# A change to a kernel

A Trainium2 kernel in raw Bass. Each change is traced through the code before it is run; then its result is given, and at the end why.

## The inputs

From the reference program:

~~~python
D_MODEL = 2048
BATCH = 1
SEQ = 256
DEPTH = 2
HEAD_DIM = 128
N_HEADS = D_MODEL // HEAD_DIM
N_SB_HEADS = N_HEADS // 2
N_FOX_HEADS = N_HEADS - N_SB_HEADS
Q_BLOCK = 128
POOL_WINDOWS = (2, 4, 8, 16)
N_POOL_GROUPS = len(POOL_WINDOWS)
POOL_GROUP = D_MODEL // N_POOL_GROUPS
D_FF = ((int(8 * D_MODEL / 3) + 255) // 256) * 256
CONV_WIDTH = 3
N_MOD = 6
EPS = 1e-6
N_ATTN_LAYERS = (DEPTH + 1) // 2
N_POOL_LAYERS = DEPTH // 2
kernel_name = "stickbreak_fox_pool_convffn_adaln"
_drawn_inputs = setup_inputs
def setup_inputs(seed: int = 0) -> dict:
    key = jax.random.key(seed)
    ks = jax.random.split(key, 16)
    n = jax.random.normal
    D, F2 = D_MODEL, 2 * D_FF
    return {
        "x": n(ks[0], (BATCH, SEQ, D), jnp.float32),
        "c": n(ks[1], (BATCH, D), jnp.float32),
        "w_mod": n(ks[2], (DEPTH, D, N_MOD * D), jnp.float32) * (0.5 * D ** -0.5),
        "b_mod": n(ks[3], (DEPTH, N_MOD * D), jnp.float32) * 0.02,
        "norm_gain": 1.0 + 0.1 * n(ks[4], (DEPTH, 2, D), jnp.float32),
        "w_attn_in": n(ks[5], (N_ATTN_LAYERS, D, 3 * D + N_FOX_HEADS), jnp.float32) * D ** -0.5,
        "b_forget": jax.random.uniform(ks[6], (N_ATTN_LAYERS, N_FOX_HEADS), jnp.float32, 1.0, 4.0),
        "w_attn_out": n(ks[7], (N_ATTN_LAYERS, D, D), jnp.float32) * D ** -0.5,
        "w_pool": n(ks[8], (N_POOL_LAYERS, N_POOL_GROUPS, POOL_GROUP, POOL_GROUP), jnp.float32) * POOL_GROUP ** -0.5,
        "pool_scale": 1.0 + 0.1 * n(ks[9], (N_POOL_LAYERS, D), jnp.float32),
        "w_up": n(ks[10], (DEPTH, D, F2), jnp.float32) * D ** -0.5,
        "conv_w": n(ks[11], (DEPTH, CONV_WIDTH, F2), jnp.float32) * CONV_WIDTH ** -0.5,
        "conv_b": n(ks[12], (DEPTH, F2), jnp.float32) * 0.02,
        "w_down": n(ks[13], (DEPTH, D_FF, D), jnp.float32) * D_FF ** -0.5,
        "final_gain": 1.0 + 0.1 * n(ks[14], (D,), jnp.float32),
    }
def setup_inputs(seed=0):
    import zlib
    import numpy as np
    out = dict(_drawn_inputs(seed))
    spreads = {}
    factors = {'conv_b': 7.199}
    for name, (base, spread) in spreads.items():
        noise = np.random.default_rng([zlib.crc32(name.encode()), seed]).standard_normal(out[name].shape)
        drawn = base * np.exp(spread * noise) if base else spread * noise
        out[name] = __import__('jax').numpy.asarray(drawn.astype(out[name].dtype))
    for name, factor in factors.items():
        out[name] = (out[name] * factor).astype(out[name].dtype)
    return out
~~~

## The kernel

This version passes the check below. Parts that the changes do not touch are left out, as marked.

~~~python
from contextlib import ExitStack
import concourse.bass as bass
from concourse import mybir
ALU = mybir.AluOpType
ACT = mybir.ActivationFunctionType
F32 = mybir.dt.float32
F32R = mybir.dt.float32r
AX_X = mybir.AxisListType.X
P = 128
NEG = -1.0e30
EPS = 1e-6
ds = bass.ds
def decoder_trunk(nc, x, c, w_mod, b_mod, norm_gain, w_attn_in, b_forget, w_attn_out, w_pool,
                  pool_scale, w_up, conv_w, conv_b, w_down, final_gain, out):
    _, SEQ, D = x.shape
    LAYERS = w_mod.shape[0]
# ... lines 17 to 21 left out
    KT = D // P
# ... lines 23 to 41 left out
    CHUNKS = w_mod.shape[2] // 512
    SH1, SC1, G1, SH2, SC2, G2 = [16 * n for n in range(6)]
    with ExitStack() as ctx:
        def sb(name, shape, dt=F32):
            return ctx.enter_context(nc.sbuf_tensor(name, shape, dt))
        def sem(name):
            return ctx.enter_context(nc.semaphore(name))
# ... lines 49 to 61 left out
        macc = sb("macc", [P, 2, 2, 512])
        prm = sb("prm", [P, 11 * P])
        mods = sb("mods", [P, LAYERS * 96])
        amul = sb("amul", [P, 2 * LAYERS, KT])
        gps = sb("gps", [P, KT])
        cond = sb("cond", [P, KT])
# ... lines 68 to 72 left out
        ones = sb("ones", [P, P])
# ... lines 74 to 87 left out
        ps = ctx.enter_context(nc.psum_tensor("ps", [P, 8, 512], F32))
        xnT = work[:, 0:4096].rearrange("p (k t) -> p k t", k=KT)
# ... lines 90 to 113 left out
        def mod_slot(c_all, j):
            if isinstance(c_all, int) and c_all < 2 and j >= 4:
                return early[:, 4 * c_all + j - 4]
            if extra(c_all, j):
                if j == 7:
                    return pmat[:, 0:3, :].rearrange("p g n -> p (g n)")[:, 0:1024].rearrange("p (k n) -> p k n", k=2)
                return work[:, 1024 * (j - 1):1024 * j].rearrange("p (k n) -> p k n", k=2)
            return mraw[:, j % 4]
# ... lines 122 to 149 left out
        early_landed = [sem(f"early_landed{n}") for n in range(8)]
        extra_landed = [sem(f"extra_landed{n}") for n in range(3)]
        consts = sem("consts")
        c_t = sem("c_transposed")
        prm_t = sem("prm_transposed")
        prm_ready = sem("prm_ready")
        x_t = sem("x_transposed")
        x_copied = sem("x_copied")
        cond_s = sem("cond_silu")
# ... lines 159 to 164 left out
        mod_acc = sem("mod_acc")
        mod_added = sem("mod_added")
        mod_red = sem("mod_reduced")
        mod_ready = sem("mod_ready")
# ... lines 169 to 171 left out
        xn0_ready = sem("xn0_ready")
# ... lines 173 to 214 left out
        for hg in range(4):
# ... lines 216 to 218 left out
            elif hg < 3:
# ... lines 220 to 222 left out
            for n in range(4):
                for kind, at in (("z", a[n]), ("c", b[n]), ("o", o[n])):
                    SCHED.setdefault(base + at, []).append((kind, 4 * hg + n))
# ... lines 226 to 229 left out
        for pos in sorted(SCHED):
# ... lines 231 to 233 left out
        def att_bank(key):
            return ps[:, 4 + ALLOC[key] % 3, 0:384]
        def out_bank(n):
            return ps[:, 4 if n in (13, 15) else 7, 0:256]
# ... lines 238 to 251 left out
        def split_at(q, j):
            u = 4 * q + j
            if isinstance(u, int) and u < START:
# ... lines 255 to 257 left out
        def slots_used(q, j, h):
            u = 4 * q + j
            if isinstance(u, int) and u < START:
                n = 3 * (u // 6) + u % 6 - 5
                return None if n < 0 else 2 * (6 * (n // 3) + 3 + n % 3) + h + 1
            return 8 * q + 2 * j + h - 3
        OUT_UNITS = [(0, 0), (0, 1), (0, 2), (1, 0), (1, 1), (1, 2), (0, 3), (1, 3)] + \
# ... lines 265 to 270 stand in the diff
        COST_F = {"z": (1.9, 1.55), "c": (0.45, 0.33), "o": (0.35, 0.65)}
        FREE = {}
        for pos in range(POS0, 59):
            own = 6.9 if pos < 21 else 5.6
            own -= (1.4 if pos < START else 0.0) + (2.45 if pos > 18 else 0.0)
            for kind, n in SCHED.get(pos, []):
                own += (COST if n < NSB else COST_F)[kind][1] - (COST if n < NSB else COST_F)[kind][0]
# ... lines 278 to 281 left out
        share, room = 10.28 * (CH_MLP - 8) / sum(FREE.values()), 0.01
        for pos in range(POS0, 59):
# ... lines 284 to 291 left out
        for pos in range(POS0, 64):
            for ch, j in mod_at(pos):
                if j == 7:
                    MOD_SUM[next(at for at in (pos + 2, pos + 1, *range(pos + 3, 64)) if at not in MOD_SUM and
                                 not any(k == "o" and n not in (13, 15) for k, n in SCHED.get(at, [])))] = ch
# ... lines 297 to 299 left out
        def o_before(pos):
            return sum(1 for q in SCHED if q < pos for s in SCHED[q] if s[0] == "o")
        MODS = {pos: 8 + sum(1 for p in range(pos) if mod_sum_at(p) is not None) for pos in range(64)}
# ... lines 303 to 310 left out
        share, spent, room = sum(WORK) / sum(STEPS[:124]), 0.0, 0.01
# ... lines 312 to 323 left out
        C_IDENT, C_ONES = 2, 3
        C_MASKS = C_ONES + 6 + 2 + 6
        C_POOL = C_MASKS + sum(1 + (2 << gr) - 1 + 4 + 2 for gr in range(4))
        block = ctx.enter_context(nc.Block())
        @block.sync
        def _(sp):
            def rows(v):
                return v.rearrange("(r p) -> r p", p=P)
            sp.dma_start(prow[0:KT, 0:P], rows(c[0])).then_inc(s_c, 16)
            sp.dma_start(x_tok[:, :, :], x[0].rearrange("(a p) n -> p a n", p=P)).then_inc(s_x, 16)
            sp.dma_start(prow[PSC:PSC + KT, 0:P], rows(pool_scale[0])).then_inc(s_prm, 16)
            sp.dma_start(prow[FGAIN:FGAIN + KT, 0:P], rows(final_gain)).then_inc(s_prm, 16)
            sp.dma_start(prow[GAIN:GAIN + 64, 0:P],
                         norm_gain.rearrange("l a (r p) -> (l a r) p", p=P)).then_inc(s_prm, 16)
            for l in range(LAYERS):
                sp.dma_start(prow[0:96, (1 + l) * P:(2 + l) * P], rows(b_mod[l])).then_inc(s_prm, 16)
                for i in range(3):
                    sp.dma_start(prow[0:FT2, CWcol(l, i):CWcol(l, i) + P], rows(conv_w[l, i])).then_inc(s_prm, 16)
# ... lines 342 to 348 stand in the diff
                    u = 4 * q + j - 4
                    if u == 2:
                        sp.wait_ge(mod_acc, 50)
                    if u % 6 >= 3:
                        sp.wait_ge(lo_ready, split_at(u // 4, u % 4)[0] + 2)
                    else:
                        sp.wait_ge(sub_used, 2 * u + 2)
                else:
                    sp.wait_ge(lo_ready, 8 * q + 2 * j - 6 - H0)
                sp.dma_start(raw[:, j % 4, :].rearrange("p (k n) -> p k n", k=UNIT_K),
                             src.rearrange("(k p) n -> p k n", p=P)).then_inc(raw_landed[j % 4], 16)
            for pos in range(48):
                if pos == 4:
                    with nc.allow_non_contiguous_dma("the eight forget columns, the bias on every partition"):
                        sp.dma_start(wf[:, :, :], w_attn_in[0, :, 3 * D:3 * D + NF]
                                     .rearrange("(k p) n -> p k n", p=P)).then_inc(s_wf, 16)
                        sp.dma_start(bfb[:, :], b_forget[0:1, :].to_broadcast([P, NF])).then_inc(s_wf, 16)
# ... lines 366 to 371 left out
            for l in range(LAYERS):
# ... lines 373 to 376 left out
                def gate_bias_row():
                    sp.dma_start(grow_mlp, b_mod[l:l + 1, 5 * D:6 * D].to_broadcast([P, D])).then_inc(gate_bias, 16)
                if l == 0:
                    sp.wait_ge(o_lo, NH)
                    gate_bias_row()
                for g0, n in BLOCKS:
# ... lines 383 to 386 left out
                    if own:
                        sp.wait_ge(pool_res, 8)
                        gate_bias_row()
                    with sp.Fori(own, n) as i:
                        for half in range(2):
                            for ks in range(4):
                                load(q + 2 * i + half, ks,
                                     w_up[l, 512 * ks:512 * ks + 512, ds(half * FF + 512 * g0 + 512 * i, 512)])
                    q += 2 * n
                    if n == 4:
                        with sp.Fori(0, 4) as i:
                            for ks in range(4):
                                load(q + i, ks, w_down[l, 512 * (g0 + ks):512 * (g0 + ks) + 512, ds(512 * i, 512)])
# ... lines 400 to 407 left out
            for b in range(8):
                k0, a = 4 * (b // 2), b % 2
                sp.wait_ge(y_ready, b + 1)
                sp.dma_start(out[0, a * P:(a + 1) * P, k0 * P:(k0 + 4) * P],
                             o_tok[:, a, k0 * P:(k0 + 4) * P]).then_inc(s_out, 16)
            sp.wait_ge(s_out, 16 * 8)
        @block.gpsimd
        def _(pool):
            steps = [0]
            def const(ins):
                ins.then_inc(consts, 1)
                steps[0] += 1
            def select(t, cmp, fill, base, cm, step):
                pool.wait_ge(consts, steps[0])
# ... lines 422 to 426 left out
            def early_piece(c_all, c_l, j):
# ... lines 428 to 432 left out
                else:
                    pool.wait_ge(mod_acc, 14 * c_all + 2 * j - 14)
                land(0, c_l, j, mod_slot(2, j), extra_landed[j - 5] if j >= 5 else mod_landed[j])
            def piece(l, c_all, c_l, j):
                if j < 4:
                    if not (isinstance(c_all, int) and c_all == 0):
                        pool.wait_ge(mod_acc, 14 * c_all + 2 * j - 6)
                elif j == 4:
                    pool.wait_ge(mod_first, 2 * c_all + 2)
                else:
                    pool.wait_ge(mod_acc, 14 * c_all + 2 * j - 8)
# ... lines 444 to 448 left out
            def first_piece(c_all, j):
                if c_all and j == 0:
                    pool.wait_ge(mod_first, 2 * c_all)
                elif c_all and j < 4:
                    pool.wait_ge(mod_acc, 14 * c_all + 2 * j - 14)
# ... lines 454 to 486 left out
            def pool_matrix(gr, part):
                w = 2 << gr
                if part == 0:
                    const(pool.memset(pmat[:, gr, :], 1.0 / w))
                    for t in range(w - 1):
                        pool.wait_ge(consts, steps[0])
# ... lines 493 to 497 left out
                else:
                    for c0 in (0, 256):
                        pool.wait_ge(consts, steps[0])
# ... lines 501 to 512 left out
        def _(pe):
            mm = nc.tensor.matmul
            def sub(q, j, h, k, last_half, first, act_hi, act_lo, g2):
# ... lines 516 to 518 left out
                for kk in range(2):
                    for t in range(4):
# ... lines 521 to 526 left out
                        i = mm(o, wl, ah, start=False, stop=last_half and kk == 1, skip_group_check=True)
                i.then_inc(sub_used, 1)
            def unit(q, j, k0, first, last, act_hi, act_lo, g2, h_need=None, sum_of=None):
                for h in range(2):
                    if h_need is not None:
                        pe.wait_ge(hlo_ready, h_need + k0 + 2 * h + 2)
                    if h and sum_of is not None:
                        mod_sum(*sum_of)
                    sub(q, j, h, k0 + 2 * h, last and h == 1, first and h == 0, act_hi, act_lo, g2)
            def unit_tok(q, j, k0, first, last, act_hi, act_lo, g2, h_need=None):
                for h in range(2):
# ... lines 538 to 542 left out
                    for kk in range(2):
                        k = k0 + 2 * h + kk
                        for a in range(QT):
                            o = ps[:, 2 * g2 + a, :]
                            ah, al = (w[:, k, a * P:(a + 1) * P] for w in (act_hi, act_lo))
                            st = first and h == 0 and kk == 0
                            sp_ = last and h == 1 and kk == 1
                            mm(o, ah, w_hi[:, s, kk, :], start=st, stop=False)
                            mm(o, ah, w_lo[:, s, kk, :], start=False, stop=False)
                            i = mm(o, al, w_hi[:, s, kk, :], start=False, stop=sp_)
                    i.then_inc(sub_used, 1)
            def unit_raw(pos):
# ... lines 555 to 557 left out
                for kk in range(UNIT_K):
                    k = 4 * ks + kk
                    pe.wait_ge(t_ready, k + 1)
                    st, sp_ = part_first(pos) and kk == 0, part_last(pos) and kk == 3
                    w = raw[:, j, UNIT_N * kk:UNIT_N * kk + UNIT_N]
                    if kind == "v":
                        for a in range(QT):
                            i = mm(ps[:, 2 * slot + a, :], xnT[:, k, a * P:(a + 1) * P], w, start=st, stop=sp_)
                    else:
                        for t in range(4):
                            i = mm(bank_tile(slot, t), w[:, t * P:(t + 1) * P], xnT[:, k, :],
                                   start=st and t % 2 == 0, stop=sp_, skip_group_check=True)
                    if kk % 2:
                        i.then_inc(sub_used, 1)
            def group_slot_free(g):
                pe.wait_ge(bank0_free, g - 1)
                pe.wait_ge(bank1_free, g - 1)
            def mod_sum(c_all, a, o_written):
                pe.wait_ge(mod_added, c_all + 1)
                if not (isinstance(c_all, int) and c_all == 0):
# ... lines 578 to 587 stand in the diff
                for t in range(4):
                    i = nc.tensor.transpose(ps[:, 7, t * P:(t + 1) * P], macc[:, a, 0, t * P:(t + 1) * P], ident[:, :])
                i.then_inc(mod_red, 1)
            def gate_sum(c_all, a):
                pe.wait_ge(mod_added, c_all + 1)
                pe.wait_ge(mod_ready, c_all)
                mm(ps[:, (4, 5, 6, 4)[c_all % 4], :], ones[:, :], macc[:, a, 0, :],
                   start=True, stop=True).then_inc(mod_red, 1)
            def gate_rows(nth, col):
                for cg, bank in enumerate(GATE_BANKS[nth]):
                    if bank in GATE_BANKS[nth][:cg]:
                        pe.wait_ge(gate_ready, 4 * nth + 1)
                    for t in range(4):
                        i = mm(ps[:, bank, t * P:(t + 1) * P], col(4 * cg + t).to_broadcast([P, P]), ident[:, :],
                               start=True, stop=True)
                    i.then_inc(gate_fill, 1)
            def transposes(n, c):
# ... lines 605 to 608 left out
                elif n == 2:
                    pe.wait_ge(t_ready, n * KT + 4 * c - 4)
                elif c == 3:
                    pe.wait_ge(t_ready, n * KT + 4)
                elif n == 1 and c == 2:
                    pe.wait_ge(mod_ready, CH_MLP)
                elif n == 3 and c == 1:
                    pe.wait_ge(pool_res, 8)
                for p in range(2):
                    for t in range(2):
                        for a in range(QT):
                            i = nc.tensor.transpose(ps[:, T_BANKS[n][c][p], (2 * t + a) * P:(2 * t + a + 1) * P],
                                                    xn[:, c % 2, a, (2 * p + t) * P:(2 * p + t + 1) * P],
                                                    ident[:, :])
                    i.then_inc(x_t, 1)
# ... lines 624 to 631 stand in the diff
                    for a in range(QT):
                        k = 2 * b + t
# ... lines 634 to 649 stand in the diff
                    pe.wait_ge(att_free, ALLOC[("z", n)] - 2)
                z = att_bank(("z", n))
                k, q = K_OF[n // 4][:, n % 4, :], Q_OF[n // 4][:, n % 4, :]
                if n < NSB:
                    mm(z[:, 0:256], k[:, 0:P], q, start=True, stop=False, skip_group_check=True)
                    i = mm(z[:, 256:384], k[:, P:2 * P], q[:, P:2 * P], start=False, stop=True, skip_group_check=True)
                else:
                    f = n - NSB
                    mm(z[:, 0:P], q[:, 0:P], k[:, 0:P], start=True, stop=False, skip_group_check=True)
                    mm(z[:, P:384], q[:, P:2 * P], k, start=False, stop=False, skip_group_check=True)
                    b0, b1 = (nls[:, a, f:f + 1].to_broadcast([P, P]) for a in range(QT))
                    mm(z[:, 0:P], b0, tri[:, :], start=False, stop=False, skip_group_check=True)
                    mm(z[:, P:2 * P], b0, tri[:, :], start=False, stop=False, skip_group_check=True)
                    mm(z[:, 2 * P:384], b0, ones[:, :], start=False, stop=False, skip_group_check=True)
                    i = mm(z[:, 2 * P:384], b1, tri[:, :], start=False, stop=True, skip_group_check=True)
                i.then_inc(z_done, 1)
            def suffix_sums(n):
# ... lines 667 to 669 left out
                mm(z[:, 0:256], negtri[:, :], spn[:, 0:256], start=False, stop=False, skip_group_check=True)
                mm(z[:, P:256], negones[:, :], spn[:, 256:384], start=False, stop=False, skip_group_check=True)
                mm(z[:, 256:384], negtri[:, :], spn[:, 256:384], start=False, stop=True,
                   skip_group_check=True).then_inc(cum_done, 1)
# ... lines 674 to 681 left out
            def head_out(n, mods_written):
# ... lines 683 to 689 left out
                elif n:
                    pe.wait_ge(o_lo, n)
                pe.wait_ge(mod_ready, mods_written)
# ... lines 693 to 695 left out
                mm(out_bank(n), va, w[:, 0:256], start=True, stop=False)
                mm(out_bank(n)[:, P:256], vb, w[:, 256:384], start=False, stop=True).then_inc(o_done, 1)
# ... lines 698 to 706 left out
            def forget_sums():
                pe.wait_ge(f_dve, 2)
                mm(ps[:, 6, 0:NF], tri[:, :], nls[:, 0, :], start=True, stop=True)
                mm(ps[:, 6, NF:2 * NF], ones[:, :], nls[:, 0, :], start=True, stop=False)
                mm(ps[:, 6, NF:2 * NF], tri[:, :], nls[:, 1, :], start=False, stop=True).then_inc(f_done, 1)
            def attention_steps(pos):
# ... lines 713 to 716 left out
                for kind, n in SCHED.get(pos, []):
                    if kind == "z":
                        scores(n)
                    elif kind == "c":
# ... lines 721 to 723 left out
                if mod_sum_at(pos) is not None and pos not in SUM_INSIDE:
                    mod_sum(*sum_in(pos))
            def sum_in(pos):
                ch = mod_sum_at(pos)
                return ch, (ch + 1) % 2, o_before(pos)
# ... lines 729 to 738 left out
            def start_unit(pos):
                if pos in (3, 4, 5, 9, 10, 11, 15, 16, 17):
                    pe.wait_ge(part_out, 2 * (3 * (pos // 6) + pos % 6 - 3) + 2)
                elif pos > 20:
# ... lines 743 to 747 left out
                elif kind == "v":
                    unit_tok(pos // 4, pos % 4, 4 * ks, part_first(pos), part_last(pos), h_hi, h_lo, 2, h_need=0)
                else:
                    unit(pos // 4, pos % 4, 4 * ks, part_first(pos), part_last(pos), h_hi, h_lo, "kq".index(kind),
                         h_need=0, sum_of=(2 * ks + 3, 0, 0) if pos in (10, 16) else None)
                if pos % 6 == (1 if ks else 2):
                    forget_logits(ks)
                if pos % 6 == 2 and ks < 3:
                    mod_sum(2 * ks + 2, 1, 0)
# ... lines 757 to 764 stand in the diff
                attention_steps(pos)
                (start_unit if pos < START else qkv_product)(pos)
            for n, (cg, ks) in enumerate(OUT_UNITS):
                pos = 48 + n
                if n == 6:
                    pe.wait_ge(mod_ready, 12)
                    pe.wait_ge(att_free, len(ALLOC))
                    pe.wait_ge(o_lo, NH)
                    gate_rows(0, lambda k: mods[:, G1 + k:G1 + k + 1])
# ... lines 774 to 781 left out
            def mlp(l):
                q, g, nm = QUAD_FFN[l], G_FFN[l], 2 * l + 1
                ch = 44
                gi = 11 * l
                def chunk_sum(quad, j):
# ... lines 787 to 789 left out
                    elif c is not None:
                        mod_flip(c, (c + 1) % 2)
                for g0, n in BLOCKS:
                    last_block = n == 3
                    def up_pair(i):
                        first = isinstance(i, int) and i == g0 == 0
# ... lines 796 to 806 left out
                        if l == 1 and g0 == 0:
                            gate_sum(i + ch, 0)
# ... lines 809 to 837 left out
            pe.wait_ge(mod_ready, 44)
# ... lines 839 to 845 left out
            def pool_tokens(gr):
# ... lines 847 to 854 left out
                mm(pool_bank(gr, 1), pmat[:, gr, 2 * P:3 * P], z1, start=False, stop=True).then_inc(pool_y, 1)
            pe.wait_ge(consts, C_POOL)
# ... lines 857 to 873 left out
        def _(act):
            def A(o, i, f, **kw):
                return nc.scalar.activation(o, i, f, **kw)
            def split(q, j):
                act.wait_ge(raw_landed[j % 4], 16 * (q + j // 4 + 1))
                for h in range(2):
                    if slots_used(q, j, h) is not None:
                        act.wait_ge(sub_used, slots_used(q, j, h))
                    A(w_hi[:, (split_at(q, j)[1] + h) % 4, :, :],
                      raw[:, j % 4, h * 1024:(h + 1) * 1024].rearrange("p (k n) -> p k n", k=2),
                      ACT.Copy).then_inc(hi_ready, 1)
            def first_products(c_all, a, red):
# ... lines 886 to 888 left out
                for kk in range(2):
                    A(macc[:, a, kk, :], mraw[:, 0, kk, :], ACT.Copy,
                      scale=cond[:, kk:kk + 1]).then_inc(mod_first, 1)
            def squares(n, cg):
                for a in range(QT):
# ... lines 894 to 898 left out
                    A(raw[:, 2 + a, 512 * cg:512 * cg + 512] if n == 0 else junk[:, a, :],
                      x_tok[:, a, 512 * cg:512 * cg + 512], ACT.Square,
                      accum_out=ssq[:, n, a, cg:cg + 1]).then_inc(sq_ready, 1)
            def root(n):
                act.wait_ge(ms_ready, n + 1)
                A(nrm[:, n, 2, :], nrm[:, n, 1, :], ACT.Sqrt).then_inc(rt_ready, 1)
            def sqrt_table():
                A(scrap[:, :], ones[:, 0:1], ACT.Sqrt)
            def gate_copy(nth, cg):
                row = grow_out if nth == 0 else grow_mlp
                act.wait_ge(gate_fill, 4 * nth + cg + 1)
                A(row[:, 512 * cg:512 * cg + 512], ps[:, GATE_BANKS[nth][cg], :], ACT.Copy).then_inc(gate_ready, 1)
            def normalized(n, c):
                if c >= 2:
                    act.wait_ge(x_t, 8 * n + 2 * c - 2)
                A(xn[:, c % 2, 1, :], x_tok[:, 1, 512 * c:512 * c + 512], ACT.Copy,
                  scale=nrm[:, n, 3, 1:2]).then_inc(xn_act, 1)
            def modulate(n, tiles=range(KT)):
                for t in tiles:
                    act.wait_ge(t_ready, n * KT + t + 1)
                    A(h_hi[:, t, :], tmpn[:, t % 4, :] if n else xnT[:, t, :], ACT.Copy).then_inc(hhi_ready, 1)
            act.wait_ge(c_t, 1)
            A(cond[:, :], ps[:, 7, 0:KT], ACT.Silu).then_inc(cond_s, 1)
            act.wait_ge(cond_s, 1)
            first_products(0, 1, None)
            for cg in range(4):
                squares(0, cg)
            root(0)
            act.wait_ge(rn_ready, 1)
            for a in range(QT):
# ... lines 929 to 944 stand in the diff
                act.wait_ge(sub_used, 2 * pos + 2)
                for b in range(2):
                    A(dst[:, at + 512 * b:at + 512 * b + 512], ps[:, 2 * "kqv".index(kind) + b, :], ACT.Copy,
                      scale=SCALE if kind == "q" else 1.0).then_inc(part_out, 1)
            def start_split(pos):
                split(pos // 4, pos % 4)
            for cq in range(3):
# ... lines 952 to 964 left out
            def softplus_tail(n):
# ... lines 966 to 969 left out
                A(L, z, ACT.Abs).then_inc(sb_act, 1)
                act.wait_ge(sb_act, 2 * n + 1)
                A(L, L, ACT.Exp, scale=-1.0).then_inc(sb_act, 1)
                act.wait_ge(sb_act, 2 * n + 2)
                A(L, L, ACT.Ln, bias=1.0).then_inc(l_ready, 1)
            def softmax_exp(n):
                f = n - NSB
                act.wait_ge(bias_ready, f + 1)
                for a, (lo, hi) in enumerate(((0, P), (P, 384))):
                    A(att[:, f % 4, lo:hi], att[:, f % 4, lo:hi], ACT.Exp, bias=fst[:, 2, f, a:a + 1],
                      accum_out=fst[:, 3, f, a:a + 1]).then_inc(p_exp, 1)
            def softmax_scale(n):
# ... lines 982 to 984 left out
                for a, (lo, hi) in enumerate(((0, P), (P, 384))):
                    i = A(att[:, f % 4, lo:hi], att[:, f % 4, lo:hi], ACT.Copy, scale=fst[:, 4, f, a:a + 1])
                i.then_inc(p_ready, 1)
            def stick_weights(n):
                act.wait_ge(att_free, ALLOC[("z", n)] + 1)
                A(weights_buf(n), weights_buf(n), ACT.Exp).then_inc(w_ready, 1)
            def head_hi(n):
                act.wait_ge(o_done, n + 1)
                A(g_hi[:, n, :], out_bank(n), ACT.Copy).then_inc(o_hi, 1)
            def attention_steps(pos):
                if pos == 22:
                    act.wait_ge(f_dve, 1)
                    A(fg[:, 1], fg[:, 0], ACT.Abs).then_inc(f_act, 1)
                    act.wait_ge(f_act, 1)
                    A(fg[:, 2], fg[:, 1], ACT.Exp, scale=-1.0).then_inc(f_act, 1)
                    act.wait_ge(f_act, 2)
                    A(fg[:, 3], fg[:, 2], ACT.Ln, bias=1.0).then_inc(f_act, 1)
# ... lines 1002 to 1012 left out
            for pos in range(POS0, 64):
                attention_steps(pos)
                if pos == 54:
                    for cg in range(4):
                        gate_copy(0, cg)
                    act.wait_ge(consts, C_ONES)
# ... lines 1019 to 1067 left out
            def pool_evict(u):
# ... lines 1069 to 1075 left out
                A(zs[:, u % 2, 0, :], ps[:, 2 * (u % 2), :], ACT.Copy).then_inc(bank0_free, 1)
            def conv_last_tap(l, used, dst, first_tile, slot, need):
                act.wait_ge(sub_used, used)
                act.wait_ge(gg_ready, need)
                for t in range(4):
                    A(dst[:, t, :], bank_tile(slot, t), ACT.Identity,
                      scale=prm[:, ds(first_tile + CWcol(l, 2) + t, 1)],
                      bias=prm[:, ds(first_tile + CBcol(l) + t, 1)]).then_inc(conv_act, 1)
            def mlp(l):
                q, g, gi = QUAD_FFN[l], G_FFN[l], 11 * l
                ch = 44
# ... lines 1087 to 1098 left out
                for g0, n in BLOCKS:
                    def up_pair(i):
# ... lines 1101 to 1117 left out
                        for b in range(2):
                            act.wait_ge((bank0_free, bank1_free)[b], g + 2 * i + 2)
                            A(yg[:, 2 * b:2 * b + 2, :], yg[:, 2 * b:2 * b + 2, :], ACT.Silu).then_inc(silu_done, 1)
# ... lines 1121 to 1163 left out
        def _(dve):
            V = nc.vector
# ... lines 1166 to 1170 left out
            def split(q, j, halves=(0, 1)):
                for h in halves:
                    high, s0 = split_at(q, j)
                    dve.wait_ge(hi_ready, high + h + 1)
                    if slots_used(q, j, h) is not None:
                        dve.wait_ge(sub_used, slots_used(q, j, h))
                    s = (s0 + h) % 4
                    V.tensor_tensor(w_lo[:, s, :, :],
# ... lines 1179 to 1201 stand in the diff
                dve.wait_ge(mod_red, c_all + 1)
                dve.wait_ge(gate_bias, 16 if c_all < 24 else 32)
                V.tensor_tensor(grow_mlp[:, 512 * cg:512 * cg + 512], ps[:, (4, 5, 6, 4)[cg], :],
                                grow_mlp[:, 512 * cg:512 * cg + 512], ALU.add).then_inc(mod_ready, 1)
            def norm_stats(n):
                dve.wait_ge(sq_ready, 8 * n + 8)
                step(V.reduce_sum(nrm[:, n, 0, :], ssq[:, n, :, :], AX_X))
                V.tensor_scalar(nrm[:, n, 1, :], nrm[:, n, 0, :], 1.0 / D, EPS, ALU.mult, ALU.add).then_inc(ms_ready, 1)
            def norm_rstd(n):
                dve.wait_ge(rt_ready, n + 1)
                V.reciprocal(nrm[:, n, 3, :], nrm[:, n, 2, :]).then_inc(rn_ready, 1)
                dve.wait_ge(rn_ready, n + 1)
            def norm_gain_vec(n, k0=0, k1=KT):
                l, m = n // 2, n % 2
                dve.wait_ge(mod_ready, k1 // 2 if n == 0 else 24 * l + (20 if m else 8))
                sc = 96 * l + (SC2 if m else SC1)
                step(V.tensor_scalar(amul[:, n, k0:k1], mods[:, sc + k0:sc + k1], 1.0, None, ALU.add))
                step(V.tensor_tensor(amul[:, n, k0:k1], amul[:, n, k0:k1],
                                     prm[:, GAIN + KT * n + k0:GAIN + KT * n + k1], ALU.mult))
            def normalized(n, c):
                if c >= 2:
                    dve.wait_ge(x_t, 8 * n + 2 * c - 2)
                V.tensor_scalar(xn[:, c % 2, 0, :], x_tok[:, 0, 512 * c:512 * c + 512], nrm[:, n, 3, 0:1], None,
# ... lines 1225 to 1227 left out
            def scaled(n, t):
                if n == 0:
                    dve.wait_ge(x_copied, t // 2 + 1)
                    src, dst = xnT[:, t, :], xnT[:, t, :]
                else:
                    dve.wait_ge(x_t, 8 * n + t // 2 + 1)
                    src = ps[:, T_BANKS[n][t // 4][t % 4 // 2], (t % 2) * 256:(t % 2) * 256 + 256]
# ... lines 1235 to 1238 left out
                V.tensor_scalar(dst, src, amul[:, n, t:t + 1], mods[:, shift_at(n) + t:shift_at(n) + t + 1],
                                ALU.mult, ALU.add).then_inc(t_ready, 1)
            def h_rest(n, t):
                dve.wait_ge(t_ready, n * KT + t + 1)
                dve.wait_ge(hhi_ready, n * KT + t + 1)
                V.tensor_tensor(h_lo[:, t, :], tmpn[:, t % 4, :] if n else xnT[:, t, :],
# ... lines 1245 to 1251 left out
            def residual(g, used, slot, row, col, gates, before):
# ... lines 1253 to 1256 left out
                for a in range(QT):
                    V.tensor_tensor(gated[:, a, :], ps[:, 2 * slot + a, :], row[:, ds(col, 512)],
                                    ALU.mult).then_inc((bank0_free, bank1_free)[a], 1)
                for a in range(QT):
                    dve.wait_ge((bank0_free, bank1_free)[a], g + 1)
                    V.tensor_tensor(x_tok[:, a, ds(col, 512)], x_tok[:, a, ds(col, 512)], gated[:, a, :],
                                    ALU.add).then_inc(x_done, 1)
            def part_add(pos):
# ... lines 1265 to 1271 left out
                for b in range(2):
                    done = part_out if pos < 18 else (bank0_free, bank1_free)[b]
                    V.scalar_tensor_tensor(dst[:, 512 * b:512 * b + 512], ps[:, 2 * slot + b, :],
# ... lines 1275 to 1277 left out
                split(pos // 4, pos % 4)
            dve.wait_ge(cond_s, 1)
            for ch in range(8):
                first = 6 * (ch // 2 - 1)
                for j in range(8):
                    piece(ch, j, (ch + 1) % 2)
                    if ch == 0 and j == 4:
# ... lines 1285 to 1291 stand in the diff
                        if ch % 2 == 0 and j == 1:
                            for t in range(2 * ch - 4, 2 * ch):
                                h_rest(0, t)
                        if (ch % 2, j) in ((0, 7), (1, 3), (1, 7)):
                            start_split(first + 3 + ((0, 7), (1, 3), (1, 7)).index((ch % 2, j)))
                        if ch >= 6 and (ch % 2, j) in ((0, 6), (1, 2), (1, 5)):
                            part_add(first + ((0, 6), (1, 2), (1, 5)).index((ch % 2, j)))
                if ch % 2:
                    cq = ch // 2
                    if ch > 1:
                        mod_bias(ch - 1, 0, first_chunk(ch - 1))
                    mod_bias(ch, 0, first_chunk(ch))
# ... lines 1304 to 1308 left out
            def stick_softplus(n):
# ... lines 1310 to 1313 left out
                step(V.scalar_tensor_tensor(spn, att_bank(("z", n)), 0.0, att[:, n % 2, :], ALU.max, ALU.add))
                V.tensor_tensor(spn, spn, keep[:, :], ALU.mult).then_inc(sp_ready, 1)
            def stick_exponent(n):
# ... lines 1317 to 1319 left out
                V.scalar_tensor_tensor(weights_buf(n), att_bank(("z", n)), 0.0, drop[:, :],
                                       ALU.min, ALU.add).then_inc(att_free, 1)
            def softmax_bias(n):
# ... lines 1323 to 1327 left out
                elif f >= 2:
                    dve.wait_ge(cum_done, NSB)
                V.tensor_tensor(pb, att_bank(("z", n)), dropf[:, :], ALU.add).then_inc(att_free, 1)
                dve.wait_ge(att_free, ALLOC[("z", n)] + 1)
                V.reduce_max(fst[:, 0, f, 0:1], pb[:, 0:P], AX_X)
                step(V.reduce_max(fst[:, 0, f, 1:2], pb[:, P:384], AX_X))
                step(V.tensor_tensor(fst[:, 1, f, :], fst[:, 0, f, :], Fq[:, f, :], ALU.add))
                V.tensor_tensor(fst[:, 2, f, :], Fq[:, f, :], fst[:, 1, f, :],
                                ALU.subtract).then_inc(bias_ready, 1)
            def softmax_rsum(n):
                f = n - NSB
                dve.wait_ge(p_exp, 2 * f + 2)
                V.reciprocal(fst[:, 4, f, :], fst[:, 3, f, :]).then_inc(rsum_ready, 1)
            def take_flipped(n):
                dve.wait_ge(cum_done, n + 1)
                dve.wait_ge(o_done, max(n - 3, NSB))
                V.tensor_copy(weights_buf(n), att_bank(("c", n))).then_inc(att_free, 1)
# ... lines 1345 to 1384 left out
            dve.wait_ge(consts, C_MASKS)
# ... lines 1386 to 1418 left out
            def mlp(l):
                q, g, gi = QUAD_FFN[l], G_FFN[l], 11 * l
                ch = 44
# ... lines 1422 to 1425 left out
                def chunk_bias(quad, j):
# ... lines 1427 to 1429 left out
                    elif c is not None:
                        dve.wait_ge(col_ready, c - 23)
                        at = P * (1 + c // CHUNKS) + 4 * (c % CHUNKS)
                        V.tensor_tensor(mods[:, 96 + 4 * (c - 24):96 + 4 * (c - 24) + 4], colsum[:, c % 2, :],
                                        prm[:, at:at + 4], ALU.add).then_inc(mod_ready, 1)
                for g0, n in BLOCKS:
# ... lines 1436 to 1476 left out
                    if g0 == 0:
                        dve.wait_ge(mod_ready, 24 * (l + 1))
# ... lines 1479 to 1490 left out
                    else:
                        for u in range(12):
                            chunk_pieces(q, u)
                            if l == 0 and u == 8:
                                dve.wait_ge(mod_ready, 24 + 12)
# ... lines 1496 to 1522 left out
            def pool_evict(u):
# ... lines 1524 to 1530 left out
                V.tensor_copy(zs[:, u % 2, 1, :], ps[:, 2 * (u % 2) + 1, :]).then_inc(bank1_free, 1)
            boundary(1, (16, 1), (16, 2))
            dve.sem_inc(gg_ready, 1)
# ... lines 1534 to 1557 left out
            for b in range(8):
# ... lines 1559 to 1561 left out
                V.scalar_tensor_tensor(o_tok[:, a, 512 * cg:512 * cg + 512], x_tok[:, a, 512 * cg:512 * cg + 512],
                                       nrm[:, 4, 3, a:a + 1], ps[:, 4 + cg, :], ALU.mult, ALU.mult).then_inc(y_ready, 1)
# ... lines 1564 to 1581 left out
~~~

## The check

Each version is built for the chip and then run in the instruction-level simulator with its race detector on. The run must end, and the outputs must be finite and agree with the reference within bounds. A version can fail by a data race, a semaphore race, a deadlock, NaN or inf, wrong values, a read of memory that it has not written, or a refusal by the build. The simulator fills memory that was never written with NaN and refuses most reads of bytes that still belong to an earlier tile.

## Change 1, to the kernel above

~~~diff
--- before.py
+++ after.py
@@ -265,6 +265,7 @@
                     [(cg, ks) for cg in (2, 3) for ks in range(4)]
         def first_chunk(s):
             return 4 * (s % 2) + s // 2
+        SEEDS = (5, 7)
         POS0 = 18
         CH_MLP = 20
         COST = {"z": (1.0, 0.65), "c": (0.55, 1.08), "o": (0.35, 0.65)}
@@ -342,7 +343,7 @@
                 sp.dma_start(prow[0:FT2, CBcol(l):CBcol(l) + P], rows(conv_b[l])).then_inc(s_prm, 16)
             def load(q, j, src):
                 if isinstance(q, int) and q == 0:
-                    sp.wait_ge(mod_acc, (22, 24, 26, 34)[j])
+                    sp.wait_ge(mod_acc, (18, 22, 24, 34)[j])
                     if j >= 2:
                         sp.wait_ge(x_t, 8)
                 elif isinstance(q, int) and 4 * q + j < START + 4:
@@ -578,10 +579,19 @@
                     pe.wait_ge(mod_ready, c_all)
                 if o_written:
                     pe.wait_ge(o_lo, o_written)
+                on_top = isinstance(c_all, int) and c_all == 1
+                at = 260 if on_top else 256
                 for t in range(4):
-                    i = mm(ps[:, 7, 256 + t:257 + t], macc[:, a, 0, t * P:(t + 1) * P], ones[:, 0:1],
-                           start=True, stop=True)
+                    i = mm(ps[:, 7, at + t:at + t + 1], macc[:, a, 0, t * P:(t + 1) * P], ones[:, 0:1],
+                           start=not on_top, stop=True, skip_group_check=on_top)
                 i.then_inc(mod_red, 1)
+            def seed_product(j):
+                pe.wait_ge(early_landed[j], 16)
+                for kk in range(2):
+                    for t in range(4):
+                        mm(ps[:, 7, 260 + t:261 + t], mod_slot(1, j)[:, kk, t * P:(t + 1) * P],
+                           cond[:, 2 * j + kk:2 * j + kk + 1], start=j == SEEDS[0] and kk == 0 and t == 0,
+                           stop=False, skip_group_check=True)
             def mod_flip(c_all, a):
                 pe.wait_ge(mod_added, c_all + 1)
                 pe.wait_ge(mod_ready, c_all)
@@ -624,8 +634,7 @@
             pe.wait_ge(consts, C_IDENT)
             pe.wait_ge(s_c, 16)
             nc.tensor.transpose(ps[:, 7, 0:KT], prow[0:KT, 0:P], ident[0:KT, 0:KT]).then_inc(c_t, 1)
-            pe.wait_ge(xn0_ready, 2)
-            for b in range(8):
+            def turn_x(b):
                 if b >= 4:
                     pe.wait_ge(x_copied, b - 3)
                 for t in range(2):
@@ -634,16 +643,23 @@
                         i = nc.tensor.transpose(ps[:, b % 4, (2 * t + a) * P:(2 * t + a + 1) * P],
                                                 xn_first[:, a, k * P:(k + 1) * P], ident[:, :])
                 i.then_inc(x_t, 1)
+            pe.wait_ge(consts, C_ONES)
+            pe.wait_ge(cond_s, 1)
+            mod_sum(0, 1, 0)
+            pe.wait_ge(xn0_ready, 2)
+            turn_x(0)
+            turn_x(1)
             pe.wait_ge(s_prm, 16 * (3 + 5 * LAYERS))
             for b in range(11):
                 i = nc.tensor.transpose(ps[:, 4 + b // 4, (b % 4) * P:(b % 4) * P + ROWS[b]],
                                         prow[0:ROWS[b], b * P:(b + 1) * P], ident[0:ROWS[b], 0:ROWS[b]])
                 if b in (3, 7, 10):
                     i.then_inc(prm_t, 1)
-            pe.wait_ge(prm_ready, 3)
-            pe.wait_ge(consts, C_ONES)
-            pe.wait_ge(cond_s, 1)
-            mod_sum(0, 1, 0)
+            for b in (2, 3, 4):
+                turn_x(b)
+            seed_product(SEEDS[0])
+            turn_x(5)
+            seed_product(SEEDS[1])
             def scores(n):
                 pe.wait_ge(bank1_free, max(3 * (n // 4) + 2, 6))
                 if ALLOC[("z", n)] >= 3:
@@ -757,8 +773,13 @@
                 if pos == 4:
                     mod_sum(3, 0, 0)
             mod_sum(1, 0, 0)
-            pe.wait_ge(x_copied, 8)
+            turn_x(6)
+            turn_x(7)
+            pe.wait_ge(x_copied, 6)
+            pe.wait_ge(prm_ready, 3)
             for pos in range(POS0):
+                if pos == 1:
+                    pe.wait_ge(x_copied, 8)
                 start_unit(pos)
             pe.wait_ge(consts, C_MASKS)
             for pos in range(POS0, 48):
@@ -929,16 +950,20 @@
                 act.wait_ge(sq_ready, 8)
                 A(xn_first[:, a, :], x_tok[:, a, :], ACT.Copy, scale=nrm[:, 0, 3, a:a + 1]).then_inc(xn0_ready, 1)
             first_products(1, 0, None)
-            for b in range(8):
+            def x_copy(b):
                 act.wait_ge(x_t, b + 1)
                 A(xnT[:, 2 * b:2 * b + 2, :].rearrange("p a n -> p (a n)"), ps[:, b % 4, :],
                   ACT.Copy).then_inc(x_copied, 1)
+            for b in range(5):
+                x_copy(b)
             for b, (n0, n1) in enumerate(((0, 4), (4, 8), (8, 11))):
                 act.wait_ge(prm_t, b + 1)
                 for k in range(n0, n1):
                     i = A(prm[:, k * P:k * P + ROWS[k]], ps[:, 4 + b, (k - n0) * P:(k - n0) * P + ROWS[k]],
                           ACT.Copy)
                 i.then_inc(prm_ready, 1)
+            for b in range(5, 8):
+                x_copy(b)
             def part_copy(pos):
                 hg, kind, ks = qkv_unit(pos)
                 dst, at = (held0, held1)[hg], 1024 * "kqv".index(kind)
@@ -1179,23 +1204,28 @@
                                     raw[:, j % 4, h * 1024:(h + 1) * 1024].rearrange("p (k n) -> p k n", k=2),
                                     w_hi[:, s, :, :].bitcast(F32), ALU.subtract).then_inc(lo_ready, 1)
             def piece(c_all, j, a):
-                if j:
+                seeded = isinstance(c_all, int) and c_all == 1
+                if j and not (seeded and j in SEEDS):
                     dve.wait_ge(*mod_landing(c_all, j))
+                    skipped = 2 * sum(1 for at in SEEDS if at < j) if seeded else 0
                     for kk in range(2):
                         k = 2 * j + kk
                         if j == 1:
                             dve.wait_ge(mod_first, 2 * c_all + kk + 1)
                         else:
-                            dve.wait_ge(mod_acc, 14 * c_all + k - 3)
+                            dve.wait_ge(mod_acc, 14 * c_all + k - skipped - 3)
                         V.scalar_tensor_tensor(macc[:, a, kk, :], mod_slot(c_all, j)[:, kk, :], cond[:, k:k + 1],
                                                macc[:, a, kk, :], ALU.mult, ALU.add).then_inc(mod_acc, 1)
                 if j == 7:
-                    dve.wait_ge(mod_acc, 14 * c_all + 14)
+                    dve.wait_ge(mod_acc, 14 * c_all + (14 - 2 * len(SEEDS) if seeded else 14))
                     V.tensor_tensor(macc[:, a, 0, :], macc[:, a, 0, :], macc[:, a, 1, :],
                                     ALU.add).then_inc(mod_added, 1)
+                    if seeded:
+                        dve.sem_inc(mod_acc, 2 * len(SEEDS))
             def mod_bias(c_all, l, c_l):
                 dve.wait_ge(mod_red, c_all + 1)
-                V.tensor_tensor(mods[:, ds(4 * c_l + 96 * l, 4)], ps[:, 7, 256:260],
+                at = 260 if isinstance(c_all, int) and c_all == 1 else 256
+                V.tensor_tensor(mods[:, ds(4 * c_l + 96 * l, 4)], ps[:, 7, at:at + 4],
                                 prm[:, ds(P * (1 + l) + 4 * c_l, 4)], ALU.add).then_inc(mod_ready, 1)
             def gate_row(c_all):
                 cg = c_all % 4
@@ -1285,7 +1315,7 @@
                         norm_stats(0)
                     if ch == 0 and j == 6:
                         norm_rstd(0)
-                    if ch == 1 and j == 6:
+                    if ch == 1 and j == 7:
                         dve.wait_ge(prm_ready, 3)
                         mod_bias(ch - 1, 0, first_chunk(ch - 1))
                     if ch >= 2:
~~~

### Trace

1. Hunks in diff order.
- `SEEDS = (5, 7)` is a new constant.
- `load`: first waits on `mod_acc` go from (22, 24, 26, 34) to (18, 22, 24, 34).
- `mod_sum`: chunk 1 writes PSUM bank 7 columns 260:264 with `start=False`; `seed_product` is new and writes the same columns from `mod_slot(1, j)` and `cond`.
- PE prologue: `turn_x` split up, `mod_sum(0, 1, 0)` moved ahead, seeds after `turn_x(4)` and `turn_x(5)`.
- PE before the units: `turn_x(6)`, `turn_x(7)`, waits on `x_copied` 6 and later 8, and on `prm_ready`.
- ACT: `x_copy` 0..4, the three prm copies, then 5..7.
- DVE `piece`: skips j = 5 and 7 of chunk 1, adjusts `mod_acc` targets, adds 4 by `sem_inc`. `mod_bias` reads column 260 for chunk 1.
- DVE loop: `mod_bias(0)` moves from j = 6 to j = 7 of chunk 1.

2. Counts on `mod_acc`. After chunk 0 the value is 14. Chunk 1 brings 16, 18, 20, 22 at j = 1..4, and j = 6 brings 23 and 24. For j = 6, kk = 0, k = 12, `skipped` = 2: the target is 14+12-2-3 = 21, which is the kk = 0 product of j = 4. For kk = 1 it is 22. At j = 7 the wait is 14+10 = 24, then `dve.sem_inc(mod_acc, 2 * len(SEEDS))` gives 28. Chunk 2 therefore starts from 28, as its formulas expect. The increment follows a wait for 24, so no product is counted early. Closed.

3. Does the sum of chunk 1 remain complete? `mod_acc` products cover j = 1, 2, 3, 4, 6, and `first_products(1, 0, None)` covers j = 0. The seeds cover j = 5 (k = 10, 11) and j = 7 (k = 14, 15), with `cond[:, 2 * j + kk:...]`. Each seed is lhsT [128, 128] times [128, 1], contracting partitions as the ones product does. Values match.

4. Accumulation bits. The first seed matmul has `start=True` at column 260, which the Trainium skill's PSUM page says clears the written bits of the whole 2 KiB bank in the written quadrants, not the data. Seeds at 261..263 then find clear bits and overwrite; kk = 1 and j = 7 add. `mod_sum(1)` uses `start=False` and adds. Between them PE runs `turn_x(5)` in bank 1 and no other printed bank 7 start. Columns 256:260 from `mod_sum(0)` keep their data. Closed for the values.

5. x transposes. `turn_x(4)` needs `x_copied` 1, `turn_x(5)` 2, `turn_x(6)` 3, `turn_x(7)` 4. ACT copies 0..4 ahead of the prm copies; copy 4 waits `x_t` 5, and `turn_x(4)` stands after the prm transposes on PE, so `prm_t` is already issued. Copy 5 needs `turn_x(5)`, which needs `seed_product(5)`, which needs only `early_landed[5]`. `mod_sum(1)` needs `mod_ready` 1, hence `prm_ready` 3, hence copies 0..4 and the prm copies; these do not need `turn_x(6)`. No cycle among the printed lines.

6. Units. Before pos 0 the waits are `x_copied` 6 and `prm_ready` 3; banks 0 and 1 were last filled by b = 4, 5. Banks 2 and 3 were filled by 6, 7, and pos 1 waits for 8. With slot 0 at pos 0 this holds; the mapping in `qkv_unit` is left out.

7. `load`: j = 2, 3 still wait `x_t` 8. What the lower `mod_acc` thresholds protect in `raw` cannot be decided, as the definition of `early` is left out. Reuse of the `early` bytes after the PE reads is also in left-out lines, with `mod_acc` reaching 28 without any wait on PE.

8. `mod_sum(0)` moved earlier. It writes bank 7 at 256:260 after `cond_s` 1, so ACT's read of columns 0:16 of that bank has finished. The prm transposes use banks 4, 5, 6. Closed.

9. Who reads bank 7 while the seeds write it? DVE runs `mod_bias(0)` at chunk 1, j = 7: `dve.wait_ge(mod_red, 1)`, then a read of `ps[:, 7, 256:260]`. Its waits are `prm_ready` 3 and `mod_red` 1. On PE, `mod_red` 1 is raised by `mod_sum(0)`, before the seeds. `prm_ready` 3 follows copies 0..4 and prm copies, which need PE only up to `turn_x(4)`, again before the seeds.

10. Does anything place the seeds after that read? `seed_product(5)` waits `early_landed[5]` only; `turn_x(5)` adds `x_copied` 2; `seed_product(7)` waits `early_landed[7]`. None of these comes from DVE. `mod_ready` 1, which the read raises, is waited for first by `mod_sum(1)` (`pe.wait_ge(mod_ready, c_all)`), after all sixteen seed matmuls.

11. Does anything place the read after the seeds? DVE at j = 7 of chunk 1 skips the product and its landing wait, waits for `mod_acc` 24, adds, and reads. The first event DVE takes from PE after the seeds is `mod_red` 2 in `mod_bias(1)`. So a PE write and a DVE read on bank 7, all quadrants, are unordered in both directions.

12. Do disjoint columns, 256:260 against 260:264, excuse it? The PSUM page says that a TensorE write and a VectorE read of the same bank and quadrant at once raise `PSUM_COLLISION` even on disjoint columns, and that guarding goes by bank and quadrant. The kernel itself orders by bank elsewhere: `head_out` writes bank 7 columns 0:256 and waits `pe.wait_ge(mod_ready, mods_written)`, and `mod_sum` waits on `o_lo`. The old code ordered `mod_bias(0)` before the next bank 7 write by `mod_ready` 1. The seeds slip in ahead of that wait.

13. Can they meet in time? The read comes after the two products of piece 6 and the add. Seed 7 comes at the landing of piece 7, close behind piece 6, as eight fp32 matmuls. Overlap is plausible, and an order-based detector needs none.

14. Weighing. Counts, values and the wait graph close. The unordered pair in bank 7, seed writes against the read in `mod_bias(0)`, is the first and only printed fault. The remaining doubt is whether a detector counts disjoint columns, and what the left-out `early` lines hold. Forecast: a bank conflict on bank 7.

Verdict before the run: it fails with a data race (chance of passing: 30 in 100).

### Result

The version failed with a data race.

~~~text
PsumBankConflict: PSUM bank conflict (core 0): DVE READ(ps) and the earlier PE WRITE(ps) both use PSUM bank 7, partitions 0-31, and nothing orders them: the earlier instruction is PE instruction #56 and engine DVE is only synchronized with PE instructions through #36.
Prior Instruction I-1614 :  PE Matmult out=[dt.float32@ps_set+3847:[[4096, 128], [1, 1]]] in=[dt.float32@cond_set+15:[[16, 128], [1, 1]], dt.float32@early_49_set+8064:[[8192, 128], [1, 128]]] start_tensor_calc=False stop_tensor_calc=False tile_size=(128, 128) tile_position=(0, 0) 
Current Instruction I-17508 : DVE TensorTensor wait:S[mod_reduced]>=1 out=[dt.float32@mods_set:[[192, 128], [1, 4]]] in=[dt.float32@ps_set+3840:[[4096, 128], [1, 4]], dt.float32@prm_set+128:[[1408, 128], [1, 4]]] op=AluOpType.add  update:S[mod_ready]++1
~~~

## Trying a fix

Steps 9 to 12 found this: PE I-1614 is the last product of `seed_product(7)` (early+8064, cond+15), DVE I-17508 the read in `mod_bias(0)`. A repair can order that bank 7 pair; PE waiting for `mod_ready` 1 also keeps the read ahead of the seeds' `start`.

~~~diff
--- before.py
+++ after.py
@@ -658,4 +658,5 @@
             for b in (2, 3, 4):
                 turn_x(b)
+            pe.wait_ge(mod_ready, 1)
             seed_product(SEEDS[0])
             turn_x(5)
~~~

The read of columns 256:260 raises `mod_ready` 1, so all sixteen seed matmuls now follow it. The read needs `mod_red` 1, `prm_ready` 3 and DVE's pieces up to j = 6, none of which needs `turn_x(5)` or a seed, so no cycle shows. The next `mod_ready` increment needs `mod_red` 2, after this wait. The remaining risk is a fault the first one hid: the lowered `mod_acc` thresholds in `load`, or reuse of the `early` bytes in left-out lines. Chance of passing: 76 in 100.

The patched version passed the check.

The run confirms that the conflict is gone and that no hidden fault showed in the simulator; the patched version was not run on a chip. The wait cures the fault: the read of bank 7 now precedes all sixteen seed matmuls. It gives up their overlap with DVE's work before the read, and also holds back `turn_x(5)`, which writes bank 1. Moving `turn_x(5)` ahead of the new wait looks possible, but was not run.

## Why change 1 failed

The deciding rule is in the message and in the Trainium skill's PSUM page: accesses by two engines to one bank and quadrant need an order even when their columns are disjoint. Before the change, `pe.wait_ge(mod_ready, c_all)` in `mod_sum` gave that order, because no bank 7 write came between it and `mod_sum(0)`. On a chip, overlap would raise `PSUM_COLLISION` and could corrupt the read; this kernel was not run on a chip.

The trace in hindsight. Steps 9 to 12 decided it and hold. Step 14's doubt whether the detector minds disjoint columns is settled: it names the bank. Step 7 rested on left-out lines for `raw` and `early`; the patched version keeps the same `load` thresholds and `sem_inc`, and the simulator accepts them. Step 6 left the slot mapping to `qkv_unit`, and step 13's overlap in time remains a guess.

To carry over. When matmuls are moved or added ahead of a wait, list every other engine's reads and writes of that PSUM bank in the same quadrants, whatever the columns, and find the semaphore that orders each one against the new writes.
